# A change to a kernel

A Trainium2 kernel in raw Bass. Each change is traced through the code before it is run; then its result is given, and at the end why.

## The inputs

From the reference program:

~~~python
D_MODEL = 1024
BATCH = 1
SEQ = 512
DEPTH = 2
A_WIDTH = 512
A_GROUPS = 8
A_CHUNK = 128
B_HEADS = 8
B_NOPE = 64
B_ROPE = 32
B_VDIM = 64
B_QK = B_NOPE + B_ROPE
B_Q_LORA = 384
B_KV_LORA = 256
Q_BLOCK = 128
ROPE_BASE = 10000.0
C_HEADS = 8
C_DK = 64
C_DV = 64
C_CONV = 4
C_CHUNK = 64
C_QKV = C_HEADS * (2 * C_DK + C_DV)
C_Z = C_HEADS * C_DV
N_BRANCH = 3
BRANCH_WIDTH = 512
D_FF = 4 * D_MODEL
EPS = 1e-6
SPLIT_SIZES = (A_WIDTH, A_WIDTH, B_Q_LORA, B_KV_LORA, B_ROPE, C_QKV, C_Z, C_HEADS, C_HEADS, N_BRANCH * D_MODEL)
D_IN = 2 * A_WIDTH + B_Q_LORA + B_KV_LORA + B_ROPE + C_QKV + C_Z + 2 * C_HEADS + N_BRANCH * D_MODEL
kernel_name = "hybrid_gated_gmlp_mla_deltanet"
_drawn_inputs = setup_inputs
def setup_inputs(seed: int = 0) -> dict:
    key = jax.random.key(seed)
    ks = jax.random.split(key, 24)
    f32 = jnp.float32
    def nrm(k, shape, scale):
        return jax.random.normal(k, shape, f32) * scale
    def gain(k, shape):
        return 1.0 + 0.02 * jax.random.normal(k, shape, f32)
    x = jax.random.normal(ks[0], (BATCH, SEQ, D_MODEL), f32)
    offset = jax.random.randint(ks[1], (BATCH, 1), 0, 4096, dtype=jnp.int32)
    positions = offset + jnp.arange(SEQ, dtype=jnp.int32)[None, :]
    dt = jnp.exp(jax.random.uniform(ks[15], (DEPTH, C_HEADS), f32) * (jnp.log(0.1) - jnp.log(0.001)) + jnp.log(0.001))
    return {
        "x": x,
        "positions": positions,
        "norm1_g": gain(ks[2], (DEPTH, D_MODEL)),
        "w_in": nrm(ks[3], (DEPTH, D_MODEL, D_IN), D_MODEL ** -0.5),
        "sgu_norm_g": gain(ks[4], (DEPTH, A_WIDTH)),
        "w_spatial": nrm(ks[5], (DEPTH, A_GROUPS, A_CHUNK, A_CHUNK), A_CHUNK ** -0.5),
        "b_spatial": gain(ks[6], (DEPTH, A_GROUPS, A_CHUNK)),
        "q_lat_norm_g": gain(ks[7], (DEPTH, B_Q_LORA)),
        "w_q_up": nrm(ks[8], (DEPTH, B_Q_LORA, B_HEADS * B_QK), B_Q_LORA ** -0.5),
        "kv_lat_norm_g": gain(ks[9], (DEPTH, B_KV_LORA)),
        "w_kv_up": nrm(ks[10], (DEPTH, B_KV_LORA, B_HEADS * (B_NOPE + B_VDIM)), B_KV_LORA ** -0.5),
        "q_norm_g": gain(ks[11], (DEPTH, B_QK)),
        "k_norm_g": gain(ks[12], (DEPTH, B_QK)),
        "conv_w": nrm(ks[13], (DEPTH, C_CONV, C_QKV), C_CONV ** -0.5),
        "a_log": jnp.log(jax.random.uniform(ks[14], (DEPTH, C_HEADS), f32, 1.0, 16.0)),
        "dt_bias": dt + jnp.log(-jnp.expm1(-dt)),
        "o_norm_g": gain(ks[16], (DEPTH, C_DV)),
        "w_branch": nrm(ks[17], (DEPTH, N_BRANCH, BRANCH_WIDTH, D_MODEL), BRANCH_WIDTH ** -0.5),
        "w_out": nrm(ks[18], (DEPTH, D_MODEL, D_MODEL), D_MODEL ** -0.5),
        "norm2_g": gain(ks[19], (DEPTH, D_MODEL)),
        "w_ff1": nrm(ks[20], (DEPTH, D_MODEL, D_FF), D_MODEL ** -0.5),
        "w_ff2": nrm(ks[21], (DEPTH, D_FF, D_MODEL), D_FF ** -0.5),
    }
def setup_inputs(seed=0):
    import zlib
    import numpy as np
    out = dict(_drawn_inputs(seed))
    spreads = {}
    factors = {'norm1_g': 2.69,
     'sgu_norm_g': 8.0,
     'b_spatial': 6.48,
     'q_lat_norm_g': 8.0,
     'kv_lat_norm_g': 8.0,
     'q_norm_g': 8.0,
     'k_norm_g': 8.0,
     'o_norm_g': 6.561}
    for name, (base, spread) in spreads.items():
        noise = np.random.default_rng([zlib.crc32(name.encode()), seed]).standard_normal(out[name].shape)
        drawn = base * np.exp(spread * noise) if base else spread * noise
        out[name] = __import__('jax').numpy.asarray(drawn.astype(out[name].dtype))
    for name, factor in factors.items():
        out[name] = (out[name] * factor).astype(out[name].dtype)
    return out
~~~

## The kernel

This version passes the check below. Parts that the changes do not touch are left out, as marked.

~~~python
from contextlib import ExitStack
import numpy as np
import concourse.bass as bass
from concourse import mybir
# ... lines 5 to 11 stand in the diff
P = 128
DEPTH = 2
SEQ = 512
D = 1024
TT = SEQ // P
KD = D // P
A_WIDTH, A_GROUPS = 512, 8
HEADS = 8
PAIRS = HEADS // 2
NOPE, ROPE, VDIM = 64, 32, 64
QK = NOPE + ROPE
Q_LORA, KV_LORA = 384, 256
CHUNK, CDIM = 64, 64
CHUNKS = SEQ // CHUNK
# ... lines 26 to 29 left out
NEG = -1.0e30
# ... lines 31 to 44 left out
TILES = (
# ... lines 46 to 52 left out
TILE_NO = {t: n for n, t in enumerate(TILES)}
# ... lines 54 to 70 left out
UCOLS = 1024
RAW, RING = 2, 4
FF0 = UNIT_NO[("ff1", 0)]
# ... lines 74 to 87 stand in the diff
                  ("qg", ROPE), ("kg", ROPE), ("qgt", 1), ("kgt", 1), ("alog", 1), ("dt", 1), ("bsp", P), ("wsp", A_GROUPS * P)):
    PRM[_name] = (_at, _at + _n)
    _at += _n
NPRM = _at
# ... lines 92 to 94 left out
class Steps:
    def __init__(self):
        self.n = 0
    def next(self):
        self.n += 1
        return self.n
class PerLayer:
    unit_split = U; unit_done = U
# ... lines 103 to 114 left out
    gate_scaled = 24; y_read = 24; m_ready = 8; m_hi = 8; m_lo = 8
    lsq_ready = 5; lsq_step = 5; lln_done = 2; linv_ready = 2; lat_val = 5; lat_hi = 5; lat_lo = 5; kr_turned = 1; kr_copied = 1; kr_placed = 1
    up_done = 12; up_copied = 16; rope_tables = 1; qkss_ready = 2; qk_root = 2; qkr_ready = 2; qk_scaled = 1; rope_first = 3; rope_second = 3; rope_high = 3; qk_ready = 3; qk_turned = 8
# ... lines 118 to 124 stand in the diff
def hybrid_trunk(nc, stream, params, x, positions, constants, out):
    with ExitStack() as ctx:
        def sb(name, shape, dt=F32):
# ... lines 128 to 134 stand in the diff
        wraw = sb("wraw", [P, RAW, UCOLS])
        wHi, wLo = sb("wHi", [P, RING, UCOLS], F32R), sb("wLo", [P, RING, UCOLS], F32R)
        cst, prm = sb("cst", [P, NCST_F32]), sb("prm", [P, NPRM])
        identr, inclr = sb("identr", [P, P], F32R), sb("inclr", [P, CHUNK], F32R)
        headr, pairr = sb("headr", [P, HEADS, P], F32R), sb("pairr", [P, 2, PAIRS, P], F32R)
        posi, posf = sb("posi", [P, TT], I32), sb("posf", [P, TT])
        epsb, epsb64, epsqk = sb("epsb", [P, 1]), sb("epsb64", [P, 1]), sb("epsqk", [P, 1])
        rstdT = sb("rstdT", [P, SEQ])
        token = sb("token", [P, 2, TT, HEADS])
        eglb, expa = sb("eglb", [P, PAIRS, CHUNKS + 1]), sb("expa", [HEADS, 1])
# ... lines 145 to 151 stand in the diff
        def at(kib, name, shape, dt=F32):
            with ExitStack() as below:
                if kib:
                    below.enter_context(nc.sbuf_tensor(f"below_{name}", [P, kib * 256], F32))
                return below.enter_context(nc.sbuf_tensor(name, shape, dt))
        tile2 = [P, 2, SEQ]
        selin = at(32, "selin", [STACK, (PAIRS + HEADS) * P])
        xT, merged = at(0, "xT", [P, KD, SEQ]), at(16, "merged", [P, KD, SEQ])
        xin, ost = at(16, "xin", [P, TT, D]), at(64, "ost", [P, TT, D])
        acc, rl = at(96, "acc", [P, SEQ]), at(98, "rl", [P, SEQ])
        bHi, bLo = at(32, "bHi", [P, 4, SEQ], F32R), at(40, "bLo", [P, 4, SEQ], F32R)
        sg, gy = at(96, "sg", tile2), at(100, "gy", tile2)
        sg2 = at(4, "sg2", tile2)
        kqT, vT = at(0, "kqT", [P, 2, PAIRS, SEQ]), at(16, "vT", [P, PAIRS, SEQ])
        convd, csq = at(84, "convd", tile2), at(56, "csq", [P, 4, SEQ])
# ... lines 167 to 173 left out
        rhsv, kend, decay = at(68, "rhsv", [P, TT, 512]), at(76, "kend", [P, TT, 512]), at(80, "decay", tile2)
        lanes, outer = at(56, "lanes", [P, 32, 32]), at(90, "outer", [P, 512])
        upper, lower = at(60, "upper", [P, TT * HEADS, 32]), at(64, "lower", [P, TT * HEADS, 32])
        r, vnew = at(56, "r", [P, PAIRS, 64]), at(58, "vnew", [P, 2, PAIRS, 64])
        state, sdec = at(88, "state", [P, PAIRS, 64]), at(90, "sdec", [P, PAIRS, 64])
        o_tm, osq = at(16, "o_tm", [P, TT, 512]), at(84, "osq", tile2)
        szz, oval = at(104, "szz", [P, 4, SEQ]), at(8, "oval", [P, 4, SEQ])
        latT, lsq, linv = at(94, "latT", [P, 5, SEQ]), at(84, "lsq", tile2), at(0, "linv", tile2)
        latHi, latLo = at(68, "latHi", [P, 5, SEQ], F32R), at(78, "latLo", [P, 5, SEQ], F32R)
        ltmp = at(88, "ltmp", tile2)
        qtm, ktm = at(48, "qtm", [P, TT, HEADS, QK]), at(0, "ktm", [P, TT, HEADS, QK])
        vtm, qksq = at(88, "vtm", [P, TT, 512]), at(32, "qksq", [P, TT, HEADS, QK])
        krot, krsum = at(100, "krot", [P, TT, ROPE]), at(101, "krsum", [P, TT])
        rtmp = at(96, "rtmp", [P, 2, TT, HEADS, ROPE // 2])
        qhT, khT = at(0, "qhT", [P, HEADS, SEQ]), at(68, "khT", [P, HEADS, SEQ])
        prob, probT, probU = at(84, "prob", tile2), at(96, "probT", [P, 4, SEQ]), at(56, "probU", [P, 2, SEQ])
# ... lines 190 to 196 stand in the diff
        ps = ctx.enter_context(nc.psum_tensor("ps", [P, 8, 512], F32))
        def c(name, i=0, n=None, parts=P):
            a, b = CST[name]
            return cst[0:parts, a + i * (n or 0):(a + (i + 1) * n if n else b)]
# ... lines 201 to 203 left out
        ident = c("ident")
        const_zero, tri_done = sem("const_zero"), sem("tri_done")
        ident_in, tables_in, consts_done = sem("ident_in"), sem("tables_in"), sem("consts_done")
# ... lines 207 to 211 left out
        unit_split, unit_done = sem("unit_split"), sem("unit_done")
# ... lines 213 to 241 left out
        rope_tables, qk_scaled, row_max_done = sem("rope_tables"), sem("qk_scaled"), sem("row_max_done")
        rope_first, rope_high, rope_second = sem("rope_first"), sem("rope_high"), sem("rope_second")
        up_done, up_copied, qkss_ready = sem("up_done"), sem("up_copied"), sem("qkss_ready")
        qk_root = sem("qk_root")
        qkr_ready, qk_ready, qk_turned, qk_copied_a = sem("qkr_ready"), sem("qk_ready"), sem("qk_turned"), sem("qk_copied_a")
        qk_copied_v = sem("qk_copied_v")
# ... lines 248 to 253 stand in the diff
        wsp_copied, sv_done = sem("wsp_copied"), sem("sv_done")
        sums_full, x_added, relu_done = sem("sums_full"), sem("x_added"), sem("relu_done")
        f_hi, f_lo, fsq_step = sem("f_hi"), sem("f_lo"), sem("fsq_step")
        out_turned, ost_copied, out_stored = sem("out_turned"), sem("ost_copied"), sem("out_stored")
        vector_step, scalar_step = sem("vector_step"), sem("scalar_step")
        bank_read = [sem(f"bank_read{bank}") for bank in range(2)]
        per = PerLayer
# ... lines 261 to 264 left out
        def output_bank(i):
            return bank_of(TILE_NO[("au", i)])
# ... lines 267 to 270 left out
        block = ctx.enter_context(nc.Block())
        @block.sync
        def _(sp):
# ... lines 274 to 282 left out
            sp.dma_start(cst[:, P:], constants[:, P:NCST_F32]).then_inc(tables_in, 16)
            sp.dma_start(posi[:], positions).then_inc(tables_in, 16)
            sp.dma_start(selin[:], constants[0:STACK, CST["pair"][0]:CST["sel"][1]]).then_inc(tables_in, 16)
# ... lines 286 to 292 left out
        def _(pool):
            def high(slot, loads):
                pool.wait_ge(raw_loaded[slot % RAW], 16 * loads)
                pool.sem_inc(split_begun, 1)
                nc.gpsimd.tensor_scalar(wHi[:, slot], wraw[:, slot % RAW], 1.0, 0.0, ALU.mult, ALU.add).then_inc(unit_high, 1)
# ... lines 298 to 316 left out
        def _(pe):
            pe.wait_ge(ident_in, 16)
            for layer in range(DEPTH):
                mm = nc.tensor.matmul
                def S(n):
                    return ps[:, 2 + n]
# ... lines 323 to 338 left out
                def sum_stream(norm):
                    pe.wait_ge(acc_step, 7 * norm + 7)
                    pe.wait_ge(tables_in, 64)
                    mm(S(2), c("ones"), acc[:], start=True, stop=True).then_inc(stat_summed, 1)
# ... lines 343 to 566 left out
                def turn_delta_output(tt):
# ... lines 568 to 570 left out
                    for j in range(PAIRS):
                        last = nc.tensor.transpose(S(4 + tt % 2)[:, j * P:(j + 1) * P], o_tm[:, tt, j * P:(j + 1) * P], ident)
                    last.then_inc(o_token_turned, 1)
                def branch_out(br, first, beside=None):
                    for d2 in range(4):
# ... lines 576 to 581 left out
                        elif d2 == 0 and first == 1:
                            project((f"gate{br}", 0), range(2, KD))
                        else:
                            project((f"gate{br}", 2 * d2))
                        if d2 == 0 and first == 1:
                            sum_av()
                        project((f"gate{br}", 2 * d2 + 1))
                        if d2 == 0:
                            pe.wait_ge(b_lo, layer * per.b_lo + (2, 6, 10)[first])
                        u = UNIT_NO[(f"y{br}", d2)]
                        slot = u % RING
# ... lines 593 to 625 left out
                for i in range(12):
# ... lines 627 to 634 left out
                    if i == 9:
                        turn_rows()
                        pe.wait_ge(consts_done, 1)
# ... lines 638 to 652 left out
                    last = nc.tensor.transpose(S(4)[:, t * ROPE:(t + 1) * ROPE], krT[:, t * P:(t + 1) * P], c("ident", parts=ROPE)[:, 0:ROPE])
# ... lines 654 to 697 left out
                def turn_heads(m):
# ... lines 699 to 706 left out
                    for n in (2 * m, 2 * m + 1):
                        for t in range(TT):
                            last = nc.tensor.transpose(S(n % 4)[0:QK, t * P:(t + 1) * P], (ktm, qtm)[m // 4][:, t, n % 8], ident)
# ... lines 710 to 716 left out
                def scores(n):
                    i, h = n // 8, n % 8
                    w = (i + 1) * P
# ... lines 720 to 727 stand in the diff
                        pe.wait_ge(qk_copied_a, layer * per.qk_copied_a + 6)
                    if n >= 2:
                        pe.wait_ge(pT_copied, layer * per.pT_copied + n - 1)
                    for kb in range(n // 8 + 1):
                        last = nc.tensor.transpose(S(2 + n % 2)[:, kb * P:(kb + 1) * P], prob[:, n % 2, kb * P:(kb + 1) * P], ident)
                    last.then_inc(pT_done, 1)
                def weigh_quad(quad):
                    i = quad // 2
                    pe.wait_ge(pT_copied, layer * per.pT_copied + 4 * quad + 4)
# ... lines 737 to 745 left out
                def spread_sums(i):
                    pe.wait_ge(pinv_ready, layer * per.pinv_ready + i + 1)
                    n = TILE_NO[("au", i)]
                    pe.wait_ge(bank_read[n % 2], layer * per.bank_read + n // 2 + 1)
# ... lines 750 to 753 left out
                for n in range(32 + 2):
                    if n < 32:
                        scores(n)
                        if n in (16, 24):
                            pe.wait_ge(inv_copied, layer * per.inv_copied + n // 8 - 1)
                        project(("au", n // 8), range(n % 8, n % 8 + 1))
                    else:
                        if n == 32:
                            pe.wait_ge(inv_copied, layer * per.inv_copied + 3)
# ... lines 763 to 765 left out
                    if n % 4 == 1 and n >= 5:
                        weigh_quad((n - 5) // 4)
                    if n % 8 == 3 and n > 8:
# ... lines 769 to 777 stand in the diff
                        if g % 4 == 3:
                            last.then_inc(wsp_turned, 1)
                def turn_av(t):
                    if t == 0:
                        pe.wait_ge(av_scaled, layer * per.av_scaled + 4)
                        pe.wait_ge(wsp_copied, layer * per.wsp_copied + 2)
                        pe.wait_ge(ainv_ready, layer * per.ainv_ready + 1)
                    if t >= 2:
                        pe.wait_ge(vtok_ready, layer * per.vtok_ready + t - 1)
                    for j in range(4):
                        last = nc.tensor.transpose(S(t % 2)[:, j * P:(j + 1) * P], avT[:, j, t * P:(t + 1) * P], ident)
                    last.then_inc(av_turned, 1)
                def mix_tokens(j):
                    pe.wait_ge(vtok_ready, layer * per.vtok_ready + 4)
# ... lines 792 to 814 left out
                for q in range(4):
                    b = q % 2
                    for f in range(8):
                        n, slot = 8 * q + f, f % RING
                        if n < 2:
                            pe.wait_ge(bank_read[n], (layer + 1) * per.bank_read)
# ... lines 821 to 844 left out
        def _(act):
            act.dma_start(cst[:, 0:P], constants[:, 0:P]).then_inc(ident_in, 16)
            act.dma_start(prm[:, 0:PRM["bsp"][0]], params[0][:, 0:PRM["bsp"][0]]).then_inc(prm_loaded, 16)
            nc.scalar.preload_act_table(ACT.Ln)
            def stream_high(norm, ready, count):
                gain = "g2" if norm % 2 else "g1"
                def square(d):
                    act.wait_ge(h_lo, 8 * norm + d + 1)
                    nc.scalar.activation(sums_bank(d) if d else acc[:], sums_bank(d), ACT.Square).then_inc(sq_ready, 1)
                if norm % 2 == 0:
                    act.wait_ge(prm_loaded, 16 * (norm // 2 + 1))
                for d in range(KD):
                    act.wait_ge(ready, count + d + 1)
                    nc.scalar.activation(hHi[:, d], sums_bank(d), ACT.Copy, scale=p(gain, d))
                    nc.scalar.copy(xT[:, d], sums_bank(d)).then_inc(x_copied, 1)
# ... lines 860 to 862 left out
            def stream_root(norm):
                act.wait_ge(stat_summed, norm + 1)
                nc.scalar.activation(rl[:], ps[:, 4], ACT.Ln, bias=epsb[:], scale=1.0 / D).then_inc(rl_done, 1)
                act.wait_ge(rl_done, norm + 1)
                nc.scalar.activation(rstdT[:], rl[:], ACT.Exp, scale=-0.5).then_inc(rstd_ready, 1)
# ... lines 868 to 874 left out
            act.wait_ge(const_zero, 1)
            for ch in range(2):
                rows = np.s_[64 * ch:64 * ch + STACK]
# ... lines 878 to 886 stand in the diff
                def S(n):
                    return ps[:, 2 + n]
                def inverse_root(o, i, scale):
                    f(o, i, ACT.Ln, bias=epsb[0:o.shape[0]], scale=scale).then_inc(scalar_step, 1)
                    act.wait_ge(scalar_step, steps.next())
                    return f(o, o, ACT.Exp, scale=-0.5)
                def branch_gates(br, first, after=None):
                    gate = sg if first else sg2
                    for d in range(KD):
# ... lines 896 to 900 left out
                        f(gate[:, d % 2], bank_of(TILE_NO[tile]), ACT.Sigmoid).then_inc(bank_read[TILE_NO[tile] % 2], 1)
                        if after:
                            after(d)
                        if first == 2 and d >= 1:
                            act.wait_ge(m_ready, layer * per.m_ready + d)
                            nc.scalar.copy(fHi[0][:, d - 1], merged[:, d - 1]).then_inc(m_hi, 1)
                    if first == 2:
                        act.wait_ge(m_ready, layer * per.m_ready + 8)
                        nc.scalar.copy(fHi[0][:, 7], merged[:, 7]).then_inc(m_hi, 1)
                act.wait_ge(x_stored, layer * per.x_stored + 16)
                def take_conv(i):
                    name, j = ("k", "q", "v")[i // 4], i % 4
                    n = TILE_NO[(name, j)]
                    act.wait_ge(bank_read[n % 2], layer * per.bank_read + n // 2 + 1)
                    dst = (kqT[:, 0, j], kqT[:, 1, j], vT[:, j])[i // 4]
                    f(dst, convd[:, i % 2], ACT.Silu).then_inc(act_tile, 1)
                    if i < 8:
# ... lines 918 to 920 left out
                        f(csq[:, i % 4], dst, ACT.Square).then_inc(csq_ready, 1)
# ... lines 922 to 930 left out
                for i in range(9):
                    if i == 1:
                        act.wait_ge(soft_abs, layer * per.soft_abs + 1)
                        f(arow[0:STACK], arow[0:STACK], ACT.Exp, scale=-1.0).then_inc(scalar_step, 1)
                        act.wait_ge(scalar_step, steps.next())
                        f(expa[:], p("alog", parts=HEADS), ACT.Exp)
                        f(arow[0:STACK], arow[0:STACK], ACT.Ln, bias=1.0).then_inc(soft_ln, 1)
                    if i == 8:
# ... lines 939 to 941 left out
                        f(lnkq[:, 1], sums[:, 1], ACT.Ln, bias=epsb64[:], scale=float(CDIM)).then_inc(ln_done, 1)
# ... lines 943 to 958 left out
                nc.scalar.copy(bsplit[0:STACK], S(5)[0:STACK]).then_inc(bsplit_ready, 1)
# ... lines 960 to 969 left out
                def square_lat(j):
                    n = TILE_NO[("lat", j)]
                    act.wait_ge(bank_read[n % 2], layer * per.bank_read + n // 2 + 1)
                    if j >= 2:
                        act.wait_ge(lsq_step, layer * per.lsq_step + j - 1)
                    f(lsq[:, j % 2], latT[:, j], ACT.Square).then_inc(lsq_ready, 1)
                def take_z(j):
                    n = TILE_NO[("z", j)]
                    act.wait_ge(z_scaled, layer * per.z_scaled + j + 1)
                    f(szz[:, j], bank_of(n), ACT.Silu).then_inc(bank_read[n % 2], 1)
                    if j == 3:
                        act.wait_ge(bank_read[n % 2], layer * per.bank_read + n // 2 + 1)
# ... lines 982 to 986 left out
                nc.scalar.copy(krope[:], S(4)[:, 0:TT * ROPE].rearrange("p (t r) -> p t r", t=TT)).then_inc(kr_copied, 1)
# ... lines 988 to 992 left out
                f(linv[:, 0], S(2), ACT.Ln, bias=epsb[:], scale=1.0 / Q_LORA).then_inc(lln_done, 1)
                act.wait_ge(lsq_step, layer * per.lsq_step + 5)
                f(linv[:, 1], S(3), ACT.Ln, bias=epsb[:], scale=1.0 / KV_LORA).then_inc(lln_done, 1)
                for n in range(2):
                    act.wait_ge(lln_done, layer * per.lln_done + n + 1)
                    f(linv[:, n], linv[:, n], ACT.Exp, scale=-0.5).then_inc(linv_ready, 1)
# ... lines 999 to 1015 left out
                def square_o(tt):
# ... lines 1017 to 1019 left out
                    f(osq[:, tt % 2], o_tm[:, tt], ACT.Square).then_inc(osq_ready, 1)
                def root_o(tt):
                    act.wait_ge(osum_ready, layer * per.osum_ready + tt + 1)
                    f(ostat[:, tt], ostat[:, tt], ACT.Sqrt, bias=epsb[:], scale=1.0 / VDIM).then_inc(o_root, 1)
# ... lines 1024 to 1032 left out
                for step in range(CHUNKS + 1):
                    rows = np.s_[0:64] if step == 0 else np.s_[64:128] if step == CHUNKS else np.s_[0:128]
                    act.wait_ge(tr_done, layer * per.tr_done + step + 1)
                    nc.scalar.copy(vnew[rows, step % 2].rearrange("p j v -> p (j v)"), S(2)[rows, 256:512]).then_inc(vnew_done, 1)
# ... lines 1037 to 1042 left out
                nc.scalar.copy(bHi[early], oval[early]).then_inc(b_hi, 1)
                act.wait_ge(oval_ready, layer * per.oval_ready + 4)
                nc.scalar.copy(bHi[final], oval[final]).then_inc(b_hi, 1)
                def latent_high(j):
                    if j < 5:
                        act.wait_ge(lat_val, layer * per.lat_val + j + 1)
                        nc.scalar.copy(latHi[:, j], ltmp[:, j % 2]).then_inc(lat_hi, 1)
                branch_gates(2, 0, latent_high)
                def heads_scale(n, order):
                    act.wait_ge(qkss_ready, layer * per.qkss_ready + order + 1)
                    f(headstat[:, n], headstat[:, n], ACT.Sqrt, bias=epsb[:] if n else epsqk[:], scale=1.0 / QK if n else 1.0).then_inc(qk_root, 1)
                act.wait_ge(y_read, layer * per.y_read + 8)
                nc.scalar.preload_act_table(ACT.Sqrt)
                for n in range(2):
                    for t in range(TT):
# ... lines 1058 to 1065 left out
                        f(qksq[:, t, h0:h0 + 4, 0:NOPE], src[:, :, 0:NOPE], ACT.Square).then_inc(up_copied, 1)
                def take_q(n):
                    for t in range(TT):
# ... lines 1069 to 1073 left out
                        f(qksq[:, t, 4 * n:4 * n + 4].rearrange("p h c -> p (h c)"), S((n * TT + t) % 4)[:, 0:384], ACT.Square).then_inc(up_copied, 1)
                def copy_heads(m):
                    act.wait_ge(qk_turned, layer * per.qk_turned + m + 1)
                    dst, gain = (khT, p("kgt", 0, QK)) if m < 4 else (qhT, p("qgt", 0, QK))
                    f(dst[0:QK, 2 * m % 8:2 * m % 8 + 2], ps[0:QK, 2 + 2 * (m % 2):4 + 2 * (m % 2)], ACT.Copy, scale=gain).then_inc(qk_copied_a, 1)
                heads_scale(1, 0)
                act.wait_ge(qkr_ready, layer * per.qkr_ready + 1)
# ... lines 1081 to 1088 left out
                def take_sums(i):
                    act.wait_ge(inv_spread, layer * per.inv_spread + i + 1)
                    if i >= 2:
                        act.wait_ge(ob_ready, layer * per.ob_ready + i - 1)
                    nc.scalar.copy(spread[:, i % 2], output_bank(i)).then_inc(inv_copied, 1)
# ... lines 1094 to 1109 stand in the diff
                    if n % 8 == 0 and n >= 16:
                        act.wait_ge(pinv_ready, layer * per.pinv_ready + n // 8 - 1)
                    f(prob[:, n % 2, 0:w], S(n % 2)[:, 0:w], ACT.Exp, bias=negmax[:, n % 2:n % 2 + 1],
                                        scale=headstat[:, 0, n:n + 1], accum_out=psums[:, n // 8 % 2, n % 8:n % 8 + 1]).then_inc(prob_done, 1)
# ... lines 1114 to 1116 left out
                        outputs_high(n // 8 - 1)
                nc.scalar.preload_act_table(ACT.Gelu)
                for j in range(4):
# ... lines 1120 to 1144 stand in the diff
                    act.wait_ge(bval_ready, layer * per.bval_ready + j + 1)
                    nc.scalar.copy(bHi[:, j], aval[:, j]).then_inc(b_hi, 1)
                branch_gates(0, 2)
# ... lines 1148 to 1152 left out
                for q in range(4):
                    for n in range(8):
# ... lines 1155 to 1157 left out
                        f(fHi[q % 2][:, n], relu[:, n % 2], ACT.Square).then_inc(f_hi, 1)
# ... lines 1159 to 1162 left out
                else:
                    for d in range(KD):
                        act.wait_ge(out_turned, d + 1)
                        nc.scalar.copy(ost[:, :, d * P:(d + 1) * P], bank_of(d).rearrange("p (t n) -> p t n", t=TT)).then_inc(ost_copied, 1)
# ... lines 1167 to 1174 left out
        def _(dve):
            turns, steps = Steps(), Steps()
# ... lines 1177 to 1189 left out
            def stream_low(norm, full, done):
# ... lines 1191 to 1194 left out
                def accumulate(d):
# ... lines 1196 to 1198 left out
                    nc.vector.tensor_tensor(acc[:], acc[:], sums_bank(d), ALU.add).then_inc(acc_step, 1)
                if norm % 2 == 0:
                    dve.wait_ge(prm_loaded, 16 * (norm // 2 + 1))
                for d in range(KD):
                    if norm:
                        sums_ready(d, full, done)
                        nc.vector.tensor_tensor(sums_bank(d), sums_bank(d), xT[:, d], ALU.add).then_inc(x_added, 1)
# ... lines 1206 to 1212 left out
            def zero_rows():
# ... lines 1214 to 1216 left out
                nc.vector.memset(gone[:], 0.0).then_inc(vector_step, 1)
                dve.wait_ge(vector_step, steps.next())
            def rotation_angles(n):
                if n == 0:
                    dve.wait_ge(tables_in, 64)
                    nc.vector.tensor_copy(posf[:], posi[:]).then_inc(rope_step, 1)
                    dve.wait_ge(rope_step, turns.next())
# ... lines 1224 to 1227 left out
                dve.wait_ge(rope_step, turns.next())
                nc.vector.tensor_scalar(cyc, ang[n], float(1 / (2 * np.pi)), 0.25 * n, ALU.mult, ALU.add).then_inc(rope_step, 1)
                dve.wait_ge(rope_step, turns.next())
                nc.vector.tensor_scalar(cyc, cyc, ROUND, -ROUND, ALU.add, ALU.add).then_inc(rope_step, 1)
                dve.wait_ge(rope_step, turns.next())
                for part in TWO_PI:
                    nc.vector.scalar_tensor_tensor(ang[n], cyc, -part, ang[n], ALU.mult, ALU.add).then_inc(rope_step, 1)
                    dve.wait_ge(rope_step, turns.next())
                if n:
                    nc.vector.tensor_scalar(ang[n], ang[n], float(np.pi / 2), None, ALU.add).then_inc(rope_step, 1)
                    dve.wait_ge(rope_step, turns.next())
                nc.vector.tensor_scalar(trig[:, n], ang[n], 3.1415925, -3.1415925, ALU.min, ALU.max).then_inc(rope_step, 1)
                dve.wait_ge(rope_step, turns.next())
# ... lines 1241 to 1244 left out
            nc.vector.tensor_scalar(tri[:], c("incl"), -1.0, None, ALU.is_ge).then_inc(tri_done, 1)
            for layer in range(DEPTH):
                tt_, ts_, stt = nc.vector.tensor_tensor, nc.vector.tensor_scalar, nc.vector.scalar_tensor_tensor
                def S(n):
                    return ps[:, 2 + n]
# ... lines 1250 to 1252 left out
                def take(o, tile):
                    scaled(o, tile).then_inc(bank_read[TILE_NO[tile] % 2], 1)
                def branch_merge(br, first, after=None, finished=None):
                    gate = sg if first else sg2
                    for d in range(KD):
                        if d % 2 == 0:
                            for gate_d in (d, d + 1):
                                tile = (f"gate{br}", gate_d)
                                scaled(bank_of(TILE_NO[tile]), tile).then_inc(gate_scaled, 1)
# ... lines 1262 to 1448 left out
                for step in range(CHUNKS + 1):
# ... lines 1450 to 1457 left out
                    if 0 < step < CHUNKS:
                        dve.wait_ge(state_done, layer * per.state_done + step)
                        tt_(sdec[:], state[:], eglb[:, :, step:step + 1].broadcast_to([P, PAIRS, 64]), ALU.mult).then_inc(sdec_done, 1)
# ... lines 1461 to 1466 left out
                    else:
                        dve.wait_ge(supd_done, layer * per.supd_done + step + 1)
                        if step:
                            rows = np.s_[64:128] if step == CHUNKS - 1 else np.s_[0:128]
                            dve.wait_ge(sdec_done, layer * per.sdec_done + step)
                            tt_(state[rows], sdec[rows], by_pair(S(3)[rows, 0:256]), ALU.add).then_inc(state_done, 1)
# ... lines 1473 to 1484 left out
                def latent(d):
# ... lines 1486 to 1494 left out
                    if d == 6:
                        dve.wait_ge(tables_in, 64)
                        tt_(p("wsp").rearrange("p (g n) -> p g n", g=8), p("wsp").rearrange("p (g n) -> p g n", g=8),
                            c("tril").unsqueeze(1).broadcast_to([P, 8, P]), ALU.mult).then_inc(wsp_masked, 1)
# ... lines 1499 to 1534 left out
                tt_(square, krope[:], krope[:], ALU.mult).then_inc(vector_step, 1)
                dve.wait_ge(vector_step, steps.next())
                nc.vector.reduce_sum(krsum[:], square, AX.X).then_inc(vector_step, 1)
# ... lines 1538 to 1540 left out
                ins.then_inc(vector_step, 1)
                steps.next()
                dve.wait_ge(vector_step, steps.next())
# ... lines 1544 to 1546 left out
                nc.vector.reciprocal(headstat[:, 1], headstat[:, 1]).then_inc(qkr_ready, 1)
                dve.wait_ge(qkr_ready, layer * per.qkr_ready + 1)
                dve.wait_ge(kr_placed, layer * per.kr_placed + 1)
                heads = ktm[:].rearrange("p t h c -> p (t h) c")[:, :, 0:NOPE]
                tt_(heads, heads, headstat[:, 1].unsqueeze(2).broadcast_to([P, TT * HEADS, NOPE]), ALU.mult)
                tt_(ktm[:, :, :, NOPE:], krot[:].unsqueeze(2).broadcast_to([P, TT, HEADS, ROPE]),
                    by_heads(headstat[:, 1]).unsqueeze(3).broadcast_to([P, TT, HEADS, ROPE]), ALU.mult).then_inc(qk_ready, 1)
                take(avT[:, 3], ("av", 3))
                dve.wait_ge(up_copied, layer * per.up_copied + 12)
                rotate_queries(0)
                sum_heads(0, 0, QK)
                dve.wait_ge(qk_ready, layer * per.qk_ready + 2)
                dve.wait_ge(up_copied, layer * per.up_copied + 16)
# ... lines 1560 to 1566 stand in the diff
                        ALU.mult).then_inc(qk_copied_v, 1)
                dve.wait_ge(qkr_ready, layer * per.qkr_ready + 2)
                def row_max(n):
                    dve.wait_ge(score_done, layer * per.score_done + n + 1)
# ... lines 1571 to 1577 stand in the diff
                    if n >= 6:
                        dve.wait_ge(pv_done, layer * per.pv_done + (n - 6) // 4 + 1)
                    nc.vector.tensor_copy(turned_probs(n)[:, 0:w], S(2 + n % 2)[:, 0:w]).then_inc(pT_copied, 1)
                def invert_sums(i):
                    dve.wait_ge(prob_done, layer * per.prob_done + 8 * i + 8)
                    if i >= 2:
                        dve.wait_ge(inv_spread, layer * per.inv_spread + i - 1)
                    nc.vector.reciprocal(pinv[:, i % 2], psums[:, i % 2]).then_inc(pinv_ready, 1)
                def normalise(i):
                    dve.wait_ge(inv_copied, layer * per.inv_copied + i + 1)
# ... lines 1588 to 1595 left out
                for n in range(32 + 1):
# ... lines 1597 to 1600 left out
                    if n % 8 == 1 and n > 8:
                        take(auT[:, n // 8 - 1], ("au", n // 8 - 1))
                        invert_sums(n // 8 - 1)
                    if n % 8 == 5 and n > 8:
                        normalise(n // 8 - 1)
                    if n % 8 == 7 and n > 8:
# ... lines 1607 to 1612 stand in the diff
                dve.wait_ge(vector_step, steps.next())
                nc.vector.tensor_copy(biasr[0:HEADS], p("bsp", parts=HEADS)).then_inc(vector_step, 1)
                dve.wait_ge(vector_step, steps.next())
                tt_(biasr[LOW:LOW + HEADS], p("bsp", parts=HEADS), biasr[0:HEADS].bitcast(F32), ALU.subtract)
                dve.wait_ge(ainv_ready, layer * per.ainv_ready + 1)
                for j in range(4):
                    stt(avT[:, j], avT[:, j], p("sgu", j), ainv[:], ALU.mult, ALU.mult).then_inc(av_scaled, 1)
                def token_values(t):
                    dve.wait_ge(av_turned, layer * per.av_turned + t + 1)
                    nc.vector.tensor_copy(vtok[:, t], S(t % 2)).then_inc(vtok_ready, 1)
                def gate_mixed(j):
                    dve.wait_ge(sv_done, layer * per.sv_done + j + 1)
                    dve.wait_ge(au_ready, layer * per.au_ready + j + 1)
                    tt_(aval[:, j], auT[:, j], S(2 + j % 2), ALU.mult).then_inc(bval_ready, 1)
# ... lines 1627 to 1631 left out
                for j in range(4):
                    dve.wait_ge(b_hi, layer * per.b_hi + 6 + j + 1)
                    tt_(bLo[:, j], aval[:, j], bHi[:, j].bitcast(F32), ALU.subtract).then_inc(b_lo, 1)
# ... lines 1635 to 1637 left out
                for q in range(4):
# ... lines 1639 to 1657 left out
                    else:
                        for d in range(KD):
                            sums_ready(d, full, done)
                            tt_(xT[:, d], xT[:, d], sums_bank(d), ALU.add).then_inc(x_added, 1)
# ... lines 1662 to 1764 left out
~~~

## The check

Each version is built for the chip and then run in the instruction-level simulator with its race detector on. The run must end, and the outputs must be finite and agree with the reference within bounds. A version can fail by a data race, a semaphore race, a deadlock, NaN or inf, wrong values, a read of memory that it has not written, or a refusal by the build. The simulator fills memory that was never written with NaN and refuses most reads of bytes that still belong to an earlier tile.

## Change 1, to the kernel above

~~~diff
--- before.py
+++ after.py
@@ -5,7 +5,6 @@
 F32 = mybir.dt.float32
 F32R = mybir.dt.float32r
 I32 = mybir.dt.int32
-BF16 = mybir.dt.bfloat16
 ALU = mybir.AluOpType
 ACT = mybir.ActivationFunctionType
 AX = mybir.AxisListType
@@ -74,14 +73,14 @@
 assert U % RING == 0 and FF0 % RING == 0
 CST = {}
 _at = 0
-for _name, _n in (("ident", P), ("incl", P), ("ind", PAIRS * 8), ("block", P), ("ones", P), ("causal", P), ("tril", P),
+for _name, _n in (("ident", P), ("incl", P), ("ind", PAIRS * 8), ("block", P), ("ones", P), ("zeros", 3 * P), ("causal", P), ("tril", P),
                   ("freq", ROPE // 2), ("pair", PAIRS * P), ("sel", HEADS * P), ("strict", P), ("level", 6 * P), ("reset", SEQ)):
     CST[_name] = (_at, _at + _n)
     _at += _n
 NCST = _at
 NCST_F32 = CST["pair"][0]
 LOW, STACK = 32, 32 + HEADS
-FRONT, BACK = 1920, 288
+FRONT, BACK = 1664, 160
 PRM = {}
 _at = 0
 for _name, _n in (("g1", KD), ("g2", KD), ("sgu", 4), ("qlat", 3), ("kvlat", 2), ("onorm", 1), ("conv", 12 * CONV),
@@ -118,7 +117,7 @@
     qk_copied_a = 6; qk_copied_v = 2
     score_done = 32; row_max = 32; max_done = 32; prob_done = 32; pT_done = 32; pT_copied = 32; pv_done = 8
     pinv_ready = 4; inv_spread = 4; inv_copied = 4; ob_ready = 4
-    av_ready = 4; asq_ready = 4; asq_step = 4; ainv_ready = 1; au_ready = 4; av_scaled = 4; av_turned = 4; vtok_ready = 4
+    av_ready = 4; asq_ready = 4; asq_added = 3; asq_step = 1; ainv_ready = 1; au_ready = 4; av_scaled = 4; av_turned = 4; vtok_ready = 4
     wsp_masked = 1; wsp_turned = 2; wsp_copied = 2; sv_done = 4
     sums_full = 30; x_added = 40; relu_done = 32; f_hi = 32; f_lo = 32; fsq_step = 32
     bank_read = 27
@@ -128,7 +127,6 @@
             return ctx.enter_context(nc.sbuf_tensor(name, shape, dt))
         def sem(name):
             return ctx.enter_context(nc.semaphore(name))
-        identb, causalb = sb("identb", [P, P], BF16), sb("causalb", [P, P], BF16)
         krope, trig = sb("krope", [P, TT, ROPE]), sb("trig", [P, 2, TT, ROPE // 2])
         sb("front", [P, (FRONT - 1536) // 4])
         hHi, hLo = sb("hHi", [P, KD, SEQ], F32R), sb("hLo", [P, KD, SEQ], F32R)
@@ -145,7 +143,7 @@
         sgn = sb("sgn", [STACK, 1])
         slope, tri = sb("slope", [STACK, 1]), sb("tri", [P, P])
         ostat = sb("ostat", [P, TT, HEADS])
-        headstat = sb("headstat", [P, 2, TT * HEADS])
+        headstat = sb("headstat", [P, 3, TT * HEADS])
         rowmax, negmax = sb("rowmax", [P, 2]), sb("negmax", [P, 2])
         psums, pinv = sb("psums", [P, 2, HEADS]), sb("pinv", [P, 2, HEADS])
         sb("back", [P, BACK // 4])
@@ -190,7 +188,7 @@
         spread, ob = at(104, "spread", [P, 2, 512]), at(108, "ob", [P, 2, 4, P])
         avT, auT, vtok = at(60, "avT", [P, 4, SEQ]), at(48, "auT", [P, 4, SEQ]), at(68, "vtok", [P, TT, 512])
         biasr = at(88, "biasr", [P, P], F32R)
-        wspT, asq, ainv, aval = at(56, "wspT", [P, 8, P]), at(76, "asq", tile2), at(80, "ainv", [P, SEQ]), at(104, "aval", [P, 4, SEQ])
+        wspT, asq, ainv, aval = at(56, "wspT", [P, 8, P]), at(76, "asq", [P, SEQ]), at(80, "ainv", [P, SEQ]), at(104, "aval", [P, 4, SEQ])
         fHi = [at(64, "fHi0", [P, 8, SEQ], F32R), at(32, "fHi1", [P, 8, SEQ], F32R)]
         fLo = [at(80, "fLo0", [P, 8, SEQ], F32R), at(48, "fLo1", [P, 8, SEQ], F32R)]
         relu = at(96, "relu", tile2)
@@ -248,6 +246,7 @@
         score_done, max_done, prob_done, pT_done = sem("score_done"), sem("max_done"), sem("prob_done"), sem("pT_done")
         pT_copied, pv_done, pinv_ready = sem("pT_copied"), sem("pv_done"), sem("pinv_ready")
         inv_spread, inv_copied, ob_ready = sem("inv_spread"), sem("inv_copied"), sem("ob_ready")
+        asq_added = sem("asq_added")
         asq_ready, asq_step, ainv_ready, av_scaled = sem("asq_ready"), sem("asq_step"), sem("ainv_ready"), sem("av_scaled")
         au_ready, av_ready = sem("au_ready"), sem("av_ready")
         av_turned, vtok_ready, wsp_masked, wsp_turned = sem("av_turned"), sem("vtok_ready"), sem("wsp_masked"), sem("wsp_turned")
@@ -720,8 +719,7 @@
                     if n >= 2:
                         pe.wait_ge(prob_done, layer * per.prob_done + n - 1)
                     bank = S(n % 2)
-                    mm(bank[:, 0:w], qhT[0:QK, h, i * P:w], khT[0:QK, h, 0:w], start=True, stop=False)
-                    mm(bank[:, i * P:w], identb[:], causalb[:], start=False, stop=True).then_inc(score_done, 1)
+                    mm(bank[:, 0:w], qhT[0:QK, h, i * P:w], khT[0:QK, h, 0:w], start=True, stop=True).then_inc(score_done, 1)
                 def turn_probs(n):
                     pe.wait_ge(prob_done, layer * per.prob_done + n + 1)
                     if n == 0:
@@ -769,9 +767,8 @@
                         spread_sums(n // 8 - 1)
                 spread_sums(3)
                 def sum_av():
-                    for j in range(4):
-                        pe.wait_ge(asq_ready, layer * per.asq_ready + j + 1)
-                        mm(S(0), c("ones"), asq[:, j % 2], start=j == 0, stop=j == 3).then_inc(asq_step, 1)
+                    pe.wait_ge(asq_added, layer * per.asq_added + 3)
+                    mm(S(0), c("ones"), asq[:], start=True, stop=True).then_inc(asq_step, 1)
                     pe.wait_ge(wsp_masked, layer * per.wsp_masked + 1)
                     for g in range(8):
                         last = nc.tensor.transpose(S(1 + g // 4)[:, g % 4 * P:(g % 4 + 1) * P], p("wsp")[:, g * P:(g + 1) * P], ident)
@@ -878,9 +875,7 @@
                 nc.scalar.copy(pairr[rows, ch].rearrange("p j n -> p (j n)"), selin[:, 0:PAIRS * P])
                 nc.scalar.copy(headr[rows, :, 64 * ch:64 * ch + 64], selin[:, PAIRS * P:].rearrange("p (h n) -> p h n", h=HEADS)[:, :, 0:64])
                 nc.scalar.copy(inclr[64 * ch:64 * ch + 64], c("incl")[64 * ch:64 * ch + 64, 64 * ch:64 * ch + 64])
-            nc.scalar.copy(identr[:], ident)
-            nc.scalar.copy(identb[:], ident)
-            nc.scalar.copy(causalb[:], c("causal")).then_inc(consts_done, 1)
+            nc.scalar.copy(identr[:], ident).then_inc(consts_done, 1)
             steps = Steps()
             for layer in range(DEPTH):
                 f = nc.scalar.activation
@@ -1094,16 +1089,12 @@
                 def outputs_high(i):
                     act.wait_ge(ob_ready, layer * per.ob_ready + i + 1)
                     nc.scalar.copy(bHi[:, :, i * P:(i + 1) * P], ob[:, i % 2]).then_inc(b_hi, 1)
-                def square_av(j):
-                    if j >= 2:
-                        act.wait_ge(asq_step, layer * per.asq_step + j - 1)
-                    f(asq[:, j % 2], avT[:, j], ACT.Square).then_inc(asq_ready, 1)
                 for n in range(32):
                     w = (n // 8 + 1) * P
                     if n == 0:
                         act.wait_ge(qkr_ready, layer * per.qkr_ready + 2)
                     act.wait_ge(row_max_done, layer * per.row_max + n + 1)
-                    f(negmax[:, n % 2:n % 2 + 1], rowmax[:, n % 2:n % 2 + 1], ACT.Copy, scale=headstat[:, 0, n:n + 1]).then_inc(max_done, 1)
+                    f(negmax[:, n % 2:n % 2 + 1], rowmax[:, n % 2:n % 2 + 1], ACT.Copy, scale=headstat[:, 2, n:n + 1]).then_inc(max_done, 1)
                     act.wait_ge(max_done, layer * per.max_done + n + 1)
                     if n >= 2:
                         act.wait_ge(pT_done, layer * per.pT_done + n - 1)
@@ -1120,25 +1111,25 @@
                     tile = TILE_NO[("av", j)]
                     act.wait_ge(bank_read[tile % 2], layer * per.bank_read + tile // 2 + 1)
                     f(avT[:, j], avT[:, j], ACT.Gelu).then_inc(av_ready, 1)
+                act.wait_ge(prob_done, layer * per.prob_done + 32)
+                act.wait_ge(pT_copied, layer * per.pT_copied + 32)
+                for j in range(4):
+                    act.wait_ge(av_ready, layer * per.av_ready + j + 1)
+                    f(S(j) if j else asq[:], avT[:, j], ACT.Square).then_inc(asq_ready, 1)
                 take_sums(3)
-                act.wait_ge(av_ready, layer * per.av_ready + 4)
-                for j in range(2):
-                    square_av(j)
+                for j in range(4):
+                    if j >= 2:
+                        n = TILE_NO[("au", j)]
+                        act.wait_ge(bank_read[n % 2], layer * per.bank_read + n // 2 + 1)
+                    f(auT[:, j], auT[:, j], ACT.Gelu).then_inc(au_ready, 1)
                 outputs_high(3)
-                for j in range(2, 4):
-                    square_av(j)
-                act.wait_ge(asq_step, layer * per.asq_step + 4)
+                act.wait_ge(asq_step, layer * per.asq_step + 1)
                 inverse_root(ainv[:], S(0), 1.0 / A_WIDTH).then_inc(ainv_ready, 1)
                 for g in range(2):
                     act.wait_ge(wsp_turned, layer * per.wsp_turned + g + 1)
                     nc.scalar.copy(wspT[:, 4 * g:4 * g + 4].rearrange("p g n -> p (g n)"), S(1 + g)).then_inc(wsp_copied, 1)
                 act.wait_ge(score_done, layer * per.score_done + 32)
                 act.dma_start(xT[:].rearrange("p k s -> p (k s)"), out.rearrange("(p a) d -> p (a d)", p=P)).then_inc(x_loaded, 16)
-                for j in range(4):
-                    if j >= 2:
-                        n = TILE_NO[("au", j)]
-                        act.wait_ge(bank_read[n % 2], layer * per.bank_read + n // 2 + 1)
-                    f(auT[:, j], auT[:, j], ACT.Gelu).then_inc(au_ready, 1)
                 branch_gates(1, 1)
                 act.wait_ge(unit_done, layer * per.unit_done + UNIT_NO[("y1", 3)] + 1)
                 for j in range(4):
@@ -1560,7 +1551,9 @@
                 rotate_queries(1)
                 sum_heads(0, 1, QK).then_inc(qkss_ready, 1)
                 dve.wait_ge(qk_root, layer * per.qk_root + 2)
-                nc.vector.reciprocal(headstat[:, 0], headstat[:, 0]).then_inc(qkr_ready, 1)
+                nc.vector.reciprocal(headstat[:, 0], headstat[:, 0]).then_inc(vector_step, 1)
+                dve.wait_ge(vector_step, steps.next())
+                ts_(headstat[:, 2], headstat[:, 0], -1.0, None, ALU.mult).then_inc(qkr_ready, 1)
                 for m in (5, 6):
                     dve.wait_ge(qk_turned, layer * per.qk_turned + m + 1)
                     ts_(qhT[0:QK, 2 * m - 8:2 * m - 6], ps[0:QK, 2 + 2 * (m % 2):4 + 2 * (m % 2)], p("qgt", 0, QK), None,
@@ -1571,7 +1564,9 @@
                     if n >= 2:
                         dve.wait_ge(prob_done, layer * per.prob_done + n - 1)
                     w = (n // 8 + 1) * P
-                    nc.vector.tensor_reduce(rowmax[:, n % 2:n % 2 + 1], S(n % 2)[:, 0:w], AX.X, ALU.max, negate=True).then_inc(row_max_done, 1)
+                    last = CST["causal"][1]
+                    nc.vector.tensor_tensor_reduce(S(n % 2)[:, 0:w], S(n % 2)[:, 0:w], cst[:, last - w:last], 1.0, NEG, ALU.add, ALU.max,
+                                                   rowmax[:, n % 2:n % 2 + 1]).then_inc(row_max_done, 1)
                 def copy_turned(n):
                     w = (n // 8 + 1) * P
                     dve.wait_ge(pT_done, layer * per.pT_done + n + 1)
@@ -1607,6 +1602,12 @@
                         outputs_low(n // 8 - 1)
                 invert_sums(3)
                 take(auT[:, 3], ("au", 3))
+                dve.wait_ge(score_done, layer * per.score_done + 32)
+                for j in range(3):
+                    dve.wait_ge(asq_ready, layer * per.asq_ready + j + 2)
+                    if j:
+                        dve.wait_ge(asq_added, layer * per.asq_added + j)
+                    tt_(asq[:], asq[:], S(j + 1), ALU.add).then_inc(asq_added, 1)
                 normalise(3)
                 outputs_low(3)
                 nc.vector.memset(biasr[:].bitcast(F32), 0.0).then_inc(vector_step, 1)
~~~

### Trace

1. Hunks in order.
 - BF16 alias removed.
 - `("zeros", 3 * P)` inserted before `causal`; `FRONT` 1920→1664, `BACK` 288→160.
 - `asq_added = 3`, `asq_step = 1`.
 - `identb`, `causalb` removed; `headstat` gets a third plane.
 - `asq` shrinks to `[P, SEQ]` at 76 KiB; semaphore `asq_added` added.
 - PE: the score is a single matmul and `sum_av` a single matmul.
 - ACT: `consts_done` moves to the `identr` copy; `negmax` scales by `headstat[:, 2]`; squares go to `asq` and S(1..3) (PSUM banks 3..5); the au Gelu moves earlier.
 - DVE: `headstat[:, 2]` is made; the row max becomes an add of the mask with a max; a three-step sum runs into `asq`.

2. Space. The fixed buffers are all printed. Before, in bytes: front part 512+512+512+384=1920; hHi/hLo 32768; wraw 8192; wHi/wLo 32768; cst 816×4=3264; prm 1294×4=5176 taking CONV as 4; identr/inclr 768; headr/pairr 8192; posi/posf 32; eps 12; rstdT 2048; token 256; eglb/expa 148; sgn/slope 8; tri 512; ostat 128; headstat 256; rowmax/negmax 16; psums/pinv 128; back 288. The sum is 96880. The highest printed overlay ends at 112 KiB (`aval`, 104+8), 114688, so 211568.
 Changes: front part 1920→1152 (−768), cst +1536, headstat +128, back −128, net +768: 212336. The Trainium skill gives about 208 KiB usable, leaving about 500. If tiny buffers round up to 32 bytes, about 270 more goes, leaving near 230. It fits on the printed sizes.

3. Mask operand. `cst[:, last - w:last]` ends at the end of `causal`. For n=0, w=128, it is exactly `causal`; for n=8, w=256, 128 zeros and `causal`; for n=31, w=512, 384 zeros and `causal`, which is all of `zeros`. The old product `identb.T @ causalb` added `causal` at `i * P:w`, so the position and orientation agree. The columns lie below `CST["pair"][0]`, inside `cst`, and come by `cst[:, P:]` under `tables_in`; DVE waits `tables_in` 64 in `rotation_angles`. The host lines that fill `constants` are left out, so the value of `zeros` is not visible.

4. Is the new reduction legal? One input is PSUM fp32 and the other SBUF, with PSUM fp32 output and a `[P,1]` SBUF accumulator. The Trainium skill's PSUM page allows VectorE at most one tensor input from PSUM and 4-byte writes there; both hold. In-place use has equal addresses. The start value NEG lies below any real row maximum, since the diagonal is unmasked. The builder's argument order cannot be checked here, but out, two inputs, scale, start value, two operators and accumulator read consistently.

5. Score handoff. PE writes S(n%2), `score_done` n+1; DVE waits that, then rewrites the bank with masked scores, `row_max_done` n+1; ACT waits that before `negmax` and exp. PE's score n waits `prob_done` n-1, meaning exp n-2 is done: for n=2, value 1. `rowmax[n%2]` is rewritten under the same `prob_done` wait, and exp n-2 itself followed `max_done`. For n=31 it waits 30. Masked entries are near −1e30 times a positive scale, so exp gives 0.

6. Sign. Formerly `negate=True` gave −max, times headstat 0. Now max times headstat 2 = −headstat 0: the same bias. The reciprocal increments `vector_step`, DVE waits `steps.next()`, then `ts_` reads it and increments `qkr_ready` once, so the total of 2 remains. ACT waits `qkr_ready` 2 at n=0, after all of plane 2 is written.

7. `consts_done`: does losing two copies drop a guard? The copies sat last on ACT; nothing reads identb or causalb any more. `identr` is now the last copy, behind pairr, headr and inclr on a queue the skill calls strict FIFO. One increment remains and PE waits 1.

8. Squares into PSUM: could ACT overwrite live banks? S(1) held score 31, last read by exp 31; `prob_done` 32 is waited. S(2) and S(3) held turned probabilities 30 and 31, read by `copy_turned`; `pT_copied` 32 is waited. `asq` at 76..78 KiB lies in `khT` (68..84); exp 31 follows score 31, so those PE reads are over. The banks of `weigh_quad` are left out; S(2) and S(3) were already in use by transposes while it ran.

9. The sum. ACT increments `asq_ready` 1..4. DVE j=0 waits 2, so `asq` and S(1) are written; j=1 waits 3 and `asq_added` 1; j=2 waits 4 and `asq_added` 2. Each add has one PSUM input. ACT writing S(2) while DVE reads S(1) concerns different banks. PE waits `asq_added` 3, then writes S(0) and transposes to S(1), S(2); all DVE reads of them are finished. S(0)'s exp 30 is behind the same chain. S(3) is next written by `mix_tokens`, after `vtok_ready` 4. Layer 1 targets are 7, 6 and 2, matching 4, 3 and 1 per layer.

10. Circular wait? ACT squares need `pT_copied` 32, issued by DVE in its loop before the adds. DVE adds need only the squares. ACT then runs `take_sums(3)`, needing PE `spread_sums(3)`, which needs `pinv_ready` 4 and au 3's `bank_read`; DVE does both before the adds. `normalise(3)` needs `inv_copied` 4, already reachable. `outputs_high(3)` needs `ob_ready` from DVE after that. PE reaches `sum_av` after `spread_sums(3)`. No cycle appears.

11. Moved Gelu: are auT 0 and 1, without their own waits, safe? `take_sums(3)` waits `inv_spread` 4, and `spread_sums` waits au's `bank_read` for each i, so the four takes are complete; j=2,3 also wait directly.
 Another guard changes: `au_ready` formerly followed `outputs_high(3)`'s read of `ob` (108..112), which `aval` (104..112) overwrites. Now it precedes it. `outputs_low(3)` is unprinted, but `ainv_ready` is issued by ACT after that copy, and DVE waits `ainv_ready` before `gate_mixed`. The overwrite remains ordered.

12. Weighing: no fault follows from the printed lines. The riskiest new accesses are the squares in S(1..3), closed by the `prob_done` and `pT_copied` waits of 32 and, towards PE, by `asq_added` 3. Remaining doubt rests on the unprinted constants builder and the narrow space margin. The forecast is that the version passes.

Verdict before the run: it passes the check (chance of passing: 82 in 100).

### Result

The version failed with a data race.

~~~text
PsumBankConflict: PSUM bank conflict (core 0): PE WRITE(ps) and the earlier Activation READ(ps) both use PSUM bank 1, partitions 0-31, and nothing orders them: the earlier instruction is Activation instruction #282 and engine PE is only synchronized with Activation instructions through #281.
Prior Instruction I-10871 : ACT TensorCopy wait:S[ob_ready]>=2 out=[dt.float32@spread_set+512:[[1024, 128], [1, 512]]] in=[dt.float32@ps_set+512:[[4096, 128], [1, 512]]]  update:S[inv_copied]++1
Current Instruction I-2687 :  PE Matmult wait:S[unit_split]>=50 out=[dt.float32@ps_set+512:[[4096, 128], [1, 512]]] in=[dt.float32r@hHi_set:[[4096, 128], [1, 512]], dt.float32r@wHi_set+1024:[[4096, 128], [1, 128]]] start_tensor_calc=True stop_tensor_calc=False tile_size=(128, 128) tile_position=(0, 0) 
~~~

## Trying a fix

PE starts a projection into PSUM bank 1 (`ps` offset 512) while nothing orders it after ACT #282, the copy of that bank into `spread[:, 1]`. Its wait, `ob_ready` 2, makes it `take_sums(3)` of layer 0. The write is likely `project((f"gate{br}", 2 * d2 + 1))` right after `sum_av()`. Formerly all squares followed `take_sums(3)`, so PE's `asq_ready` 4 in `sum_av` covered the copy. The change issues the squares first; `asq_added` 3 reaches only the last square, #281. The `bank_read` increment for au 3 precedes `spread_sums(3)`, so it cannot cover the later copy. A repair must make PE wait for `inv_copied` 4 before that projection, as the printed waits of 1, 2 and 3 do earlier; the squares keep their new place.

~~~diff
--- before.py
+++ after.py
@@ -585,4 +585,5 @@
                         if d2 == 0 and first == 1:
                             sum_av()
+                            pe.wait_ge(inv_copied, layer * per.inv_copied + 4)
                         project((f"gate{br}", 2 * d2 + 1))
                         if d2 == 0:
~~~

The fourth `inv_copied` increment belongs to the very copy named, so the bank 1 write now follows it. No cycle arises: `take_sums(3)` needs `spread_sums(3)`, already issued by PE, and `ob_ready` 2. No count or buffer changes. The y1 products still wait for `b_lo`, which covers `normalise(3)`. Remaining risks are a later fault hidden by this stop, and the unprinted filling of `zeros`; both weigh less than the closed gap. Chance of passing: 85 in 100.

The patched version passed the check.

The run confirms that waiting for the fourth `inv_copied` cures the fault; the patched version was not run on a chip. No order beyond the copy is added, only the overlap of that copy with the next bank 1 projection is given up. The head of `sum_av` would serve too, holding back more. The try's "must make PE wait for `inv_copied` 4" is too strict: a wait for the layer's first `au_ready`, which ACT now issues after the copy, would order the pair as well. That `b_lo` "covers `normalise(3)`" rests partly on the unprinted `outputs_low`; the writer's identity was marked likely, because `project`, `bank_of` and `TILES` are left out.

## Why change 1 failed

The deciding rule is on the Trainium skill's PSUM page: two engines on one bank and quadrant need a semaphore between them. Before the change, order on ACT's own queue let one wait vouch for the copy as well. A chip could be harmed: a late copy would collide with the matmul or read gate values, though the last add, the sum and the transposes come before that matmul, and none of them waits for the copy.

The trace in hindsight. Step 10 asked only for a cycle: "PE reaches `sum_av` after `spread_sums(3)`. No cycle appears." That PE has written the sums says nothing of ACT having read them. Steps 8 and 9 tested S(0) to S(3), and no step visited `output_bank(3)`. The new wait on `asq_added` (step 9) and the squares ahead of `take_sums(3)` (step 10) were both seen, but what the removed `pe.wait_ge(asq_ready, ...)` had also vouched for was not listed. The printed `inv_copied + 3` as PE's highest wait, followed by a projection right after `sum_av()`, pointed to the gap; that both accesses use bank 1 is settled by the message. Step 12's "no fault follows from the printed lines" is therefore false, and the doubts it kept lay elsewhere.

Two details are inexact. Step 9's "Layer 1 targets are 7, 6 and 2": DVE's `asq_ready` targets there are 6, 7 and 8, while 6 for PE's `asq_added` and 2 for `asq_step` are right. Step 10's "DVE adds need only the squares" omits DVE's wait for `score_done` 32, which closes no cycle.

To carry over. When instructions are moved ahead of another on one engine, check which earlier wait on their semaphore also vouched for that other instruction, and find or add a wait that covers it before another engine's next conflicting access to its operands; on one PSUM bank and quadrant, any access by another engine conflicts.
